# A change to a kernel

A Trainium2 kernel in Tile. Each change is traced through the code before it is run; then its result is given, and at the end why.

## The inputs

From the reference program:

~~~python
D_MODEL = 1024
BATCH = 1
SEQ = 1024
DEPTH = 1
MLA_HEADS = 8
QK_NOPE = 64
QK_ROPE = 32
V_HEAD = 64
Q_LORA = 256
KV_LORA = 128
ROPE_THETA = 10000.0
Q_BLOCK = 128
MLA_WIDTH = MLA_HEADS * V_HEAD
RWKV_HEADS = 8
RWKV_HEAD = 64
RWKV_WIDTH = RWKV_HEADS * RWKV_HEAD
DECAY_LORA = 64
A_LORA = 64
GATE_LORA = 128
GN_EPS = 64e-5
N_BRANCHES = 2
MIX_WIDTH = MLA_WIDTH + RWKV_WIDTH
FFN_HIDDEN = 2816
CONV_WIDTH = 3
NORM_EPS = 1e-6
MLA_COLS = Q_LORA + KV_LORA + QK_ROPE
RWKV_COLS = 3 * RWKV_WIDTH + A_LORA + 2 * DECAY_LORA + 2 * GATE_LORA
GATE_COLS = N_BRANCHES * D_MODEL
IN_COLS = MLA_COLS + RWKV_COLS + GATE_COLS
kernel_name = "hybrid_mla_rwkv7_gated_encoder"
~~~

The reference program's inputs, by name, type and shape:

~~~text
x: float32 [1, 1024, 1024]
positions: int32 [1, 1024]
norm_mix_g: float32 [1, 1024]
w_in: float32 [1, 1024, 4448]
b_gate: float32 [1, 2, 1024]
q_a_norm_g: float32 [1, 256]
kv_a_norm_g: float32 [1, 128]
w_uq: float32 [1, 256, 768]
w_ukv: float32 [1, 128, 1024]
qn_norm_g: float32 [1, 64]
qr_norm_g: float32 [1, 32]
kn_norm_g: float32 [1, 64]
kr_norm_g: float32 [1, 32]
shift_mu: float32 [1, 2, 1984]
w0: float32 [1, 2, 512]
w2: float32 [1, 2, 64, 512]
a0: float32 [1, 512]
a2: float32 [1, 64, 512]
g2: float32 [1, 2, 128, 512]
k_k: float32 [1, 512]
k_a: float32 [1, 512]
r_k: float32 [1, 8, 64]
ln_x_g: float32 [1, 512]
ln_x_b: float32 [1, 512]
w_o: float32 [1, 1024, 1024]
w_merge: float32 [1, 1024, 1024]
norm_ffn_g: float32 [1, 1024]
w_ffn_gate: float32 [1, 1024, 2816]
w_ffn_up: float32 [1, 1024, 2816]
ffn_conv_w: float32 [1, 3, 2816]
ffn_conv_b: float32 [1, 2816]
w_ffn_down: float32 [1, 2816, 1024]
~~~

## The kernel

This version passes the check below. Parts that the changes do not touch are left out, as marked.

~~~python
import math
from contextlib import ExitStack
import numpy as np
import concourse.bass as bass
import concourse.tile as tile
from concourse import mybir
from concourse._compat import with_exitstack
F32 = mybir.dt.float32
R = mybir.dt.float32r
I32 = mybir.dt.int32
AF = mybir.ActivationFunctionType
ALU = mybir.AluOpType
# ... lines 13 to 15 left out
D = 1024
T = 1024
FFN = 2816
NF = FFN // 128
NCH = 16
C = 64
NPAIR = 4
DECAY = math.exp(-0.5)
GN_EPS = 64e-5
EPS = 1e-6
GROUPS = ((0, 6), (6, 12), (12, 17), (17, 22))
C_ID, C_B64, C_ONE, C_CTR, C_B16, C_MF, C_TI = 0, 128, 256, 384, 512, 640, 768
C_FREQ = 1280
C_EPS = 1281
C_GNE = 1282
C_KKB = 1283
NCONST = 1284
# ... lines 33 to 38 stand in the diff
LAG = 4
PROLOGUE = {
    0: ((0, 0, "a0", 9), (0, 0, "a1", 9)), 6: ((0, 0, None, 2),), 7: ((0, 0, None, 2),), 8: ((0, 0, "inv", 9), (0, 1, "b0", 9)),
    10: ((0, 1, "b1", 9),), **{k: ((0, 1, None, 1),) for k in range(14, 20)}, 20: ((0, 1, "sb", 9),), 26: ((0, 0, "u", 9),),
    **{k: ((0, 1, None, 1),) for k in range(28, 32)}, 33: ((1, 0, "a0", 9),),
    38: ((0, 0, "y", 9),), 41: ((0, 0, "t", 9), (1, 0, "a1", 9),),
    **{k: ((1, 0, None, 1),) for k in range(48, 52)}, 52: ((1, 0, "inv", 9),), 60: ((1, 1, "b0", 9),),
}
SLOT = {
    0: ((1, 1, "b1", 9),), **{k: ((1, 1, None, 1),) for k in range(3, 9)}, 9: ((1, 1, "sb", 9),),
    **{k: ((1, 1, None, 1),) for k in range(11, 15)},
    13: ((1, 1, None, 1), (2, 0, "a0", 9), (1, 0, "u", 9)),
    14: ((1, 1, None, 1), (2, 0, "a1", 9),), 15: ((1, 0, "y", 9),), 17: ((1, 0, "t", 9),),
# ... lines 52 to 56 left out
VSPEC = (
    ("gmix", 8), ("bgate", 16), ("mp", 16), ("mn", 16), ("gqa", 2), ("gkva", 1), ("gqn", 1), ("gkn", 1),
    ("gq1", 1), ("gq2", 1), ("gkr", 1), ("w0f", 4), ("w0b", 4), ("a0", 4), ("kk", 4), ("ka", 4), ("rk", 4),
# ... lines 60 to 67 left out
T_CQ, T_CKV, T_L1, T_L2, T_GF, T_GB, T_RKV, T_GATE = 0, 2, 3, 4, 5, 6, 7, 19
NT_IN = 35
@with_exitstack
def block_kernel(ctx: ExitStack, tc: tile.TileContext, a):
    nc = tc.nc
    V, S, G = nc.vector, nc.scalar, nc.gpsimd
    mult, add, sub = ALU.mult, ALU.add, ALU.subtract
    H = (slice(0, 64), slice(64, 128))
    NOSYNC = mybir.DependencyInfo(mybir.DependencyClass.NoSync, mybir.DependencyReason.DATA)
    def pool(name, bufs=1, side="left", space=bass.MemoryType.SB):
        return tc.tile_pool(name=name, bufs=bufs, side=side, space=space, reuse_waits="tile")
    def psum(name, bufs=1, side="left"):
        return tc.tile_pool(name=name, bufs=bufs, side=side, space=PSUM, reuse_waits="tile")
# ... lines 81 to 85 left out
    def act(out, in_, func, **kw):
        name = SETS.get(func)
        if name is None:
            return S.activation(out, in_, func, **kw)
        if name != cur["set"]:
            ld = S.preload_act_table_set(name)
            for g in cur["group"]:
                tc.add_manual_dep(ld.ins, g.ins.name, NOSYNC, reason="table set order")
            if cur["load"] is not None and not cur["group"]:
                tc.add_manual_dep(ld.ins, cur["load"].ins.name, NOSYNC, reason="table set order")
            cur.update(set=name, load=ld, group=[])
        i = S.activation(out, in_, func, **kw)
        tc.add_manual_dep(i.ins, cur["load"].ins.name, NOSYNC, reason="table set order")
        cur["group"].append(i)
        return i
    cst = cp.tile([128, NCONST], F32, name="cst")
    nc.sync.dma_start(cst, a["consts"])
    vec = cp.tile([128, NVEC], F32, name="vec")
    nc.sync.dma_start(vec, a["vecs"])
    ident = cst[:, C_ID:C_ID + 128]
    b64 = cst[:, C_B64:C_B64 + 128]
    ones = cst[:, C_ONE:C_ONE + 128]
    ctr = cst[:, C_CTR:C_CTR + 128]
    b16 = cst[:, C_B16:C_B16 + 128]
    eps = cst[:, C_EPS:C_EPS + 1]
    gneps = cst[:, C_GNE:C_GNE + 1]
    kkb = cst[:, C_KKB:C_KKB + 1]
    def vc(name, i=0, rows=slice(0, 128)):
        o = VOFF[name] + i
        return vec[rows, o:o + 1]
    def dt(name, shape):
        return dr.tile(shape, F32, name=name)
    d_gate = [dt(f"d_gate{j}", [128, T]) for j in range(16)]
    d_gl = [dt(f"d_gl{d}", [128, T]) for d in range(2)]
    d_rw = {q: [dt(f"d_{q}{p}", [128, T]) for p in range(NPAIR)]
            for q in ("r", "v", "kk", "x1", "x2", "s0", "s1", "bo")}
    d_qh = [dt(f"d_qh{h}", [96, T]) for h in range(8)]
    d_ql = [dt(f"d_ql{h}", [96, T]) for h in range(8)]
    d_kh = [dt(f"d_kh{h}", [64, T]) for h in range(8)]
    d_kl = [dt(f"d_kl{h}", [64, T]) for h in range(8)]
    d_krh = dt("d_krh", [32, T])
    d_krl = dt("d_krl", [32, T])
    d_vh = dt("d_vh", [4, 128, 8, 128])
    d_vl = dt("d_vl", [4, 128, 8, 128])
    d_oa = [dt(f"d_oa{p}", [128, T]) for p in range(NPAIR)]
    d_ob = [dt(f"d_ob{p}", [128, T]) for p in range(NPAIR)]
    def halves(n=T):
        return [slice(i, i + 512) for i in range(0, n, 512)]
    def split(x, hi, lo, eng=None):
        S.copy(hi, x)
# ... lines 136 to 146 stand in the diff
        n = len(xs)
        for k, (xh, xl) in enumerate(xs):
            ws = slice(k * 128, (k + 1) * 128)
            for hs in halves():
                nc.tensor.matmul(ps[:, hs], wh[:, ws], xh[:, hs], start=(first and k == 0), stop=False)
                nc.tensor.matmul(ps[:, hs], wh[:, ws], xl[:, hs], start=False, stop=False)
            for hs in halves():
                nc.tensor.matmul(ps[:, hs], wl[:, ws], xh[:, hs], start=False, stop=(last and k == n - 1))
    def mm32(ps, w, x, first=True, last=True):
        for hs in halves():
            nc.tensor.matmul(ps[:, hs], w, x[:, hs], start=first, stop=last)
    def rsqrt_(out, ss, scale, bias):
        act(out, ss, AF.Ln, scale=scale, bias=bias)
        act(out, out, AF.Exp, scale=-0.5)
    scb_ = ExitStack()
    cbp = scb_.enter_context(pool("cbp"))
    smask = cbp.tile([128, 512], F32, name="smask")
    G.memset(smask, 1.0)
    G.memset(smask.rearrange("p (c t) -> p c t", t=C)[:, :, 0:1], 0.0)
# ... lines 166 to 200 stand in the diff
    V.tensor_scalar(c0, c0, -1.0, 1.0, op0=mult, op1=add)
    ka1 = ap_.tile([128, 4], F32, name="ka1")
    oka = VOFF["ka"]
    V.tensor_scalar(ka1, vec[:, oka:oka + 4], -1.0, 1.0, op0=mult, op1=add)
# ... lines 205 to 235 stand in the diff
        V.tensor_scalar(ang, ang, cst[:, C_FREQ:C_FREQ + 1], None, op0=mult)
        magic = 12582912.0
        for dst, off, fin in ((sinT, 0.0, 0.0), (cosT, 0.25, 0.5 * math.pi)):
            kq = tt("kq")
            V.tensor_scalar(kq, ang, 1.0 / (2 * math.pi), off, op0=mult, op1=add)
            V.tensor_scalar(kq, kq, magic, -magic, op0=add, op1=add)
            src = ang
            rest = 2 * math.pi
            for bits in (8, 8, 8, 24):
                if bits == 24:
                    cc = float(np.float32(rest))
                else:
                    m, e = math.frexp(rest)
                    cc = math.ldexp(math.floor(m * 2 ** bits), e - bits)
                rest -= cc
                V.scalar_tensor_tensor(out=dst, in0=kq, scalar=-cc, in1=src, op0=mult, op1=add)
                src = dst
            pi_ = 3.1415925
            if fin:
                V.tensor_scalar(dst, dst, fin, pi_, op0=add, op1=ALU.min)
                V.tensor_scalar(dst, dst, -pi_, None, op0=ALU.max)
# ... lines 257 to 458 stand in the diff
    wk = sb.enter_context(pool("wk"))
    def v3(t):
        return t.rearrange("p (c t) -> p c t", t=C)
    def scb():
# ... lines 463 to 469 stand in the diff
    state = {}
    def half(src):
        t = wk.tile([128, 512], F32, tag="ld", name="ld", bufs=4)
        nc.sync.dma_start(t, src)
        return t
    def dirs(d, t):
        return v3(t if d == 0 else t[:, ::-1])
    def prep_a(p, w, n, q):
        hts = (HT[w], HT[1 - w])
        Pp = wk.tile([128, NCH, C + 1], F32, tag="Pp", name="Pp")
        iP = wk.tile([128, NCH, C], F32, tag="iP", name="iP")
        pin, pex, last = Pp[:, :, 1:65], Pp[:, :, 0:64], Pp[:, :, 64:65]
        G.memset(Pp[:, :, 0:1], 1.0)
        for d in range(2):
            sg = half(d_rw[f"s{d}"][p][:, hts[d]])
            t = sg if d == 0 else sg[:, ::-1]
            V.tensor_tensor_scan(t, smask, t, 0.0, mult, add)
            act(pin[:, DS[d]], dirs(d, sg), AF.Exp, scale=-DECAY)
            act(iP[:, DS[d]], dirs(d, sg), AF.Exp, scale=DECAY)
        pcs = wk.tile([128, NCH], F32, tag="pcs", name="pcs", bufs=3)
        V.tensor_copy(pcs[:, :, None], last)
        q.update(pin=pin, pcs=pcs)
        yield "a0", 0
        BK = wk.tile([128, NCH, 128], F32, tag="BK", name="BK")
        AXk = wk.tile([128, NCH, C], F32, tag="AXk", name="AXk")
        for key, eng, dst, f in (("x1", G, BK[:, :, 0:64], iP), ("kk", V, AXk, pex), ("x2", G, BK[:, :, 64:128], iP)):
            for d in range(2):
                eng.tensor_tensor(out=dst[:, DS[d]], in0=dirs(d, half(d_rw[key][p][:, hts[d]])), in1=f[:, DS[d]], op=mult)
        q.update(BK=BK, AXk=AXk)
        yield "a1", 0
        NM = wk.tile([128, NCH, C], F32, tag="NM", name="NM")
        for c0_ in (0, 8):
            ps = scb()
            p3 = ps.rearrange("p (c t) -> p c t", t=C)
            for c in range(8):
                for h, hs in enumerate(H):
# ... lines 506 to 522 left out
        for s in range(31):
# ... lines 524 to 527 left out
            if s == 0 and "dve" in state:
                tc.add_manual_dep(t.ins, state["dve"].ins.name, NOSYNC, reason="after the recurrence's step")
# ... lines 530 to 534 left out
        for h in range(2):
            for b in range(2):
                i0 = (h * 2 + b) * 32
# ... lines 538 to 551 left out
        ps = scb()
# ... lines 553 to 562 left out
        ps = scb()
# ... lines 564 to 573 left out
    def prep_b(p, w, n, q):
# ... lines 575 to 587 left out
        for c0_ in (0, 8):
            p3 = [scb().rearrange("p (c t) -> p c t", t=C) for _ in H]
            for c in range(8):
                for j in range(2):
                    for h, hs in enumerate(H):
                        js = H[j ^ h]
# ... lines 594 to 598 left out
        for h, hs in enumerate(H):
# ... lines 600 to 627 left out
    def chain(w, q, osb):
# ... lines 629 to 655 left out
        for i in range(8):
            fin = w == 1 and i == 7
            first = w == 0 and i == 0
            ct = ctb()
            for d in range(2):
                for h, hs in enumerate(H):
                    ks = H[1 - h] if first else slice(0, 128)
# ... lines 663 to 699 left out
    def gnorm(p, w, osb):
# ... lines 701 to 703 left out
        for d in range(2):
# ... lines 705 to 707 left out
            bo = wk.tile([128, 512], F32, tag="gbo", name="gbo")
            nc.sync.dma_start(bo, d_rw["bo"][p][:, hs])
            gl = wk.tile([128, 512], F32, tag="ggl", name="ggl")
            nc.sync.dma_start(gl, d_gl[d][:, hs])
            sq = wk.tile([128, 512], F32, tag="gy", name="gsq", bufs=2)
            S.activation(sq, osb[:, d, :], AF.Square)
            yield 0
            ps = scb()
            nc.tensor.matmul(ps, b64, sq, start=True, stop=True)
            rs = wk.tile([128, 512], F32, tag="grs", name="grs")
            rsqrt_(rs, ps, 1.0 / 64, gneps)
            V.scalar_tensor_tensor(out=rs, in0=osb[:, d, :], scalar=vc("lng", p), in1=rs, op0=mult, op1=mult)
            y = wk.tile([128, 512], F32, tag="gy", name="gy", bufs=2)
            V.scalar_tensor_tensor(out=y, in0=rs if d == 0 else rs[:, ::-1], scalar=vc("lnb", p), in1=bo, op0=add, op1=add)
            yield 853
            ps = scb()
            nc.tensor.matmul(ps, g2, gl, start=True, stop=True)
            if w == 0:
                V.tensor_tensor(out=ob[:, hs], in0=ps, in1=y, op=mult)
            else:
                V.tensor_tensor(out=y, in0=ps, in1=y, op=mult)
                G.tensor_tensor(out=ob[:, hs], in0=ob[:, hs], in1=y, op=add)
            yield 853
        if w == 1:
            nc.sync.dma_start(d_ob[p], ob)
    wk0 = sb.enter_context(pool("wk0"))
    wk1_ = []
    units = [(p, w) for p in range(NPAIR) for w in range(2)]
    qs_ = [{} for _ in units]
    preps = [(prep_a(p, w, n, qs_[n]), prep_b(p, w, n, qs_[n])) for n, (p, w) in enumerate(units)]
    def advance(n, part, until=None, count=1):
        cost = 0
        while n < 8 and count > 0:
            x = next(preps[n][part], None)
            if x is None:
                break
            if x[1]:
                count -= 1
            cost += x[1]
# ... lines 747 to 753 stand in the diff
                yield from gates_gen(j, gp)
        for k, _ in enumerate(rest_of_gates()):
            for n, part, until, count in PROLOGUE.get(k, ()):
                advance(n, part, until, count)
    saR.close()
    pv = sb.enter_context(psum("pv", 1, "right"))
    wk1_.append(sb.enter_context(pool("wk1", side="right")))
    at = sb.enter_context(pool("at", side="right"))
    vh, vl = (at.tile([128, 8, 192], R, name=f"v{x}") for x in "hl")
    qk = [(at.tile([128, T], R, name=f"qh{i}"), at.tile([128, T], R, name=f"kh{i}")) for i in range(2)]
    ql, kl = at.tile([128, T], R, name="ql"), at.tile([128, T], R, name="kl")
    for qh, kh in qk:
        nc.sync.dma_start(kh[64:96, :].bitcast(F32), d_krh)
        for hs in halves():
            for t in (qh, kh):
                V.tensor_scalar(t[96:128, hs], smask[96:128, :], 0.0, None, op0=mult)
            V.tensor_scalar(kh[96:97, hs], smask[96:97, :], 0.0, 1.0, op0=mult, op1=add)
    for hs in halves():
# ... lines 772 to 774 left out
    for i in range(2):
        z = smask[:, 0:256].rearrange("p (c t) -> p c t", t=64)
        V.tensor_scalar(vh[:, 4 * i:4 * i + 4, 64:128], z, 0.0, 1.0, op0=mult, op1=add)
        V.tensor_scalar(vl[:, 4 * i:4 * i + 4, 64:128], z, 0.0, None, op0=mult)
    def maxima(h):
        qh, kh = qk[h % 2]
        mx2 = at.tile([128, 8, 2], F32, tag="mx2", name="mx2", bufs=2)
        for qt in range(8):
            for i2, hs in enumerate(halves()):
# ... lines 784 to 786 left out
                yield 213
        mx = at.tile([128, 8], F32, tag="mx", name="mx", bufs=2)
        V.tensor_tensor(out=mx, in0=mx2[:, :, 0], in1=mx2[:, :, 1], op=ALU.max)
# ... lines 790 to 803 left out
        hs = HT[part]
        nc.sync.dma_start(ql[0:96, hs].bitcast(F32), d_ql[h][:, hs])
        nc.sync.dma_start(kl[0:64, hs].bitcast(F32), d_kl[h][:, hs])
    def load_v(p, part):
        ks = slice(4 * part, 4 * part + 4)
        for dst, src in ((vh, d_vh), (vl, d_vl)):
            for i in range(2):
                nc.sync.dma_start(dst[:, ks, 128 * i:128 * i + 64].bitcast(F32), src[p, :, ks, 64 * i:64 * i + 64])
    def attention():
# ... lines 813 to 815 left out
        for part in range(2):
# ... lines 817 to 820 left out
        def values(h, q2, kt, ph, pl):
# ... lines 822 to 824 left out
            qs = HT[q2]
# ... lines 826 to 840 left out
        for h in range(8):
            qh, kh = qk[h % 2]
            nxt = maxima(h + 1) if h < 7 else iter(())
            done = 0
            for q2 in range(2):
                qs = HT[q2]
                for kt in range(8):
                    ks = slice(kt * 128, (kt + 1) * 128)
# ... lines 849 to 862 left out
                    step = q2 * 8 + kt
                    if step == 0 and h < 7:
                        load_h(h + 1)
                    while done < min(18, 18 * (step - 3) // 9):
                        cost += next(nxt, 0)
                        done += 1
                    yield cost
                    if len(late) > LAG:
                        values(*late.pop(0))
                        yield 640
        while late:
            values(*late.pop(0))
            yield 640
# ... lines 876 to 879 left out
    for u, (p, w) in enumerate(units):
# ... lines 881 to 884 left out
        for k, _ in enumerate(chain(w, qs_[u], osb)):
            for dn_, part, until, count in SLOT.get(k, ()):
                spent += advance(u + dn_, part, until, count)
            if gn and k >= GN_AT:
                spent += next(gn, None) or 0
            while spent < total * (k + 1) / 24 and sent < quota:
                x = next(att, None)
                if x is None:
                    break
                sent += x
                spent += x
        if gn:
            for _ in gn:
                pass
        gn = gnorm(p, w, osb)
        next(gn)
    for _ in att:
# ... lines 902 to 911 stand in the diff
    x2 = xp2.tile([128, 8, T], F32, name="x2")
    for j in range(8):
        nc.sync.dma_start(x2[:, j, :], a["xT"][j * 128:(j + 1) * 128, :])
    with ExitStack() as sc2:
        op = sc2.enter_context(pool("op", side="right"))
        oh = op.tile([128, 8, T], R, name="oh")
        ol = op.tile([128, 8, T], R, name="ol")
        yp = sc2.enter_context(pool("yp", side="right"))
        yh = yp.tile([128, 8, T], R, name="yh")
        yl = yp.tile([128, 8, T], R, name="yl")
        for i in range(8):
            t = yp.tile([128, T], F32, tag="gt0", name="ld")
            nc.sync.dma_start(t, (d_oa + d_ob)[i])
            split(t, oh[:, i, :], ol[:, i, :], V)
        for j in range(8):
            acc = []
            for br in range(2):
                wh, wl = wload(a["w_o"][j, :, br * 512:(br + 1) * 512], 512)
                ps = big4()
# ... lines 931 to 937 stand in the diff
            split(acc[0], yh[:, j, :], yl[:, j, :], V)
        for j in range(8):
            wh, wl = wload(a["w_merge"][j], 1024)
            ps = big4()
            mm3(ps, wh, wl, [(yh[:, k, :], yl[:, k, :]) for k in range(8)])
            V.tensor_tensor(out=x2[:, j, :], in0=ps, in1=x2[:, j, :], op=add)
    h2p = ctx.enter_context(pool("h2p", side="right"))
    h2h = h2p.tile([128, 8, T], R, name="h2h")
    h2l = h2p.tile([128, 8, T], R, name="h2l")
    fp = ctx.enter_context(pool("fp", side="right"))
    ss = big4()
    for k in range(8):
        sq = fp.tile([128, T], F32, tag="f0", name="sq2", bufs=2)
        S.activation(sq, x2[:, k, :], AF.Square)
        mm32(ss, ones, sq, k == 0, k == 7)
    rs = fp.tile([128, T], F32, tag="f1", name="rs2", bufs=2)
    rsqrt_(rs, ss, 1.0 / D, eps)
    for k in range(8):
        xn = fp.tile([128, T], F32, tag="f0", name="xn2", bufs=2)
        V.scalar_tensor_tensor(out=xn, in0=x2[:, k, :], scalar=vc("gffn", k), in1=rs, op0=mult, op1=mult)
        split(xn, h2h[:, k, :], h2l[:, k, :], V)
    h2x = [(h2h[:, k, :], h2l[:, k, :]) for k in range(8)]
    sh = fp.tile([128, 6, T], R, name="sh")
    sl = fp.tile([128, 6, T], R, name="sl")
    for gi, (f0, f1) in enumerate(GROUPS):
        for f in range(f0, f1):
            wh, wl = wload(a["w_fg"][f], 1024)
            pg = big4()
            mm3(pg, wh, wl, h2x)
            wh, wl = wload(a["w_fu"][f], 1024)
            pu = big4()
            mm3(pu, wh, wl, h2x)
            cv = fp.tile([128, T], F32, tag="f0", name="cv", bufs=2)
            S.activation(cv, pg, AF.Identity, scale=vc("cw1", f), bias=vc("cb", f))
            V.scalar_tensor_tensor(out=cv[:, 1:], in0=pg[:, :-1], scalar=vc("cw0", f), in1=cv[:, 1:], op0=mult, op1=add)
# ... lines 973 to 978 left out
        for j in range(8):
            wh, wl = wload(a["w_fd"][j, :, f0 * 128:f1 * 128], n * 128)
# ... lines 981 to 1012 left out
def _layout(x):
# ... lines 1014 to 1030 left out
    def sh(m):
        l2 = np.concatenate([m[1664:1728], z])
# ... lines 1033 to 1050 left out
        "w_in": win, "w_uq": _tiles(uq), "w_uk": _tiles(ukv[:, :, 0:64].reshape(128, 512)),
# ... lines 1052 to 1068 left out
~~~

## The check

Each version is built for the chip and then run in the instruction-level simulator with its race detector on. The run must end, and the outputs must be finite and agree with the reference within bounds. A version can fail by a data race, a semaphore race, a deadlock, NaN or inf, wrong values, a read of memory that it has not written, or a refusal by the build. The simulator fills memory that was never written with NaN and refuses most reads of bytes that still belong to an earlier tile. Tile gives a tile its slot at its first write; tiles of one tag take their slots in the order in which the code first writes them, while other ready work may be reordered; a deadlock over slots is found when the kernel is built.

## Change 1, to the kernel above

~~~diff
--- before.py
+++ after.py
@@ -33,6 +33,9 @@
 KK_SHIFT = 22
 SC_BUFS = 2
 NG_A = 8
+XORDER = (("w", 0), ("x", 0), ("x", 1), ("w", 1), ("x", 2), ("x", 3), ("m", 0, 0), ("m", 0, 1), ("m", 1, 0), ("m", 1, 1),
+          ("m", 0, 2), ("m", 1, 2), ("m", 0, 3), ("m", 1, 3), ("x", 4), ("x", 5), ("x", 6), ("x", 7), ("w", 2),
+          *(("m", t, k) for k in range(4, 8) for t in range(2)), *(("m", 2, k) for k in range(8)))
 PE_BUFS = 2
 PH_BUFS = 5
 PL_BUFS = 4
@@ -136,11 +139,11 @@
         (eng or G).tensor_tensor(out=lo, in0=x, in1=hi.bitcast(F32), op=sub)
     wpool = {}
     def wload(src, n, tag="w"):
-        wp = wpool[0]
-        raw = wp.tile([128, n], F32, tag="wraw", name=f"{tag}raw")
+        wp = wpool[tag]
+        raw = wp.tile([128, n], F32, tag=f"{tag}raw", name=f"{tag}raw")
         nc.sync.dma_start(raw, src)
-        hi = wp.tile([128, n], R, tag="whi", name=f"{tag}hi")
-        lo = wp.tile([128, n], R, tag="wlo", name=f"{tag}lo")
+        hi = wp.tile([128, n], R, tag=f"{tag}hi", name=f"{tag}hi")
+        lo = wp.tile([128, n], R, tag=f"{tag}lo", name=f"{tag}lo")
         split(raw, hi, lo)
         return hi, lo
     def mm3(ps, wh, wl, xs, first=True, last=True):
@@ -166,35 +169,85 @@
     TTt = [cbp.tile([128, NCH, C], F32, name=f"TT{d}") for d in range(2)]
     for d in range(2):
         G.memset(TTt[d], 0.0)
+    man = ExitStack()
+    man.enter_context(tc.manual_schedule(engines={mybir.EngineType.PE}))
     saR = ExitStack()
     psA = saR.enter_context(psum("psA", 2, "right"))
     hp = saR.enter_context(pool("hp", side="right"))
-    hh = hp.tile([128, 8, T], R, name="hh")
-    hl = hp.tile([128, 8, T], R, name="hl")
-    wpool[0] = saR.enter_context(pool("wpa", 2, side="right"))
-    def big():
-        return psA.tile([128, T], F32, tag="b2", name="b2")
+    rstd = hp.tile([128, T], F32, name="rstd")
+    hx = [(hp.tile([128, T], R, name=f"hh{k}"), hp.tile([128, T], R, name=f"hl{k}")) for k in range(8)]
+    wpool["w"] = saR.enter_context(pool("wpa", 2, side="right"))
     saL = ExitStack()
     psm = saL.enter_context(psum("psm", 2))
-    def mid():
-        return psm.tile([128, T], F32, tag="m2", name="m2")
+    ap_ = saL.enter_context(pool("ap"))
+    cosT, sinT = (ap_.tile([128, T], F32, name=n) for n in ("cosT", "sinT"))
+    cqh, cql = (ap_.tile([128, 2, T], R, name=n) for n in ("cqh", "cql"))
+    ckh, ckl = (ap_.tile([128, T], R, name=n) for n in ("ckh", "ckl"))
+    l1, l2 = (ap_.tile([128, T], F32, name=n) for n in ("l1", "l2"))
+    a2w = ap_.tile([128, 512], F32, name="a2w")
+    HT = (slice(0, 512), slice(512, 1024))
+    def big():
+        ps = psA.tile([128, T], F32, tag="b2", name="b2")
+        return ps
+    def up1():
+        return psm.tile([128, 512], F32, tag="up", name="up")
+    def ss1():
+        return psm.tile([128, 512], F32, tag="ss", name="ss")
+    def mmk(outs, wh, wl, x, first, last):
+        xh, xl = x
+        for o, hs in zip(outs, HT):
+            nc.tensor.matmul(o, wh, xh[:, hs], start=first, stop=False)
+            nc.tensor.matmul(o, wh, xl[:, hs], start=False, stop=False)
+        for o, hs in zip(outs, HT):
+            nc.tensor.matmul(o, wl, xh[:, hs], start=False, stop=last)
+    cqps = [big(), big()]
+    ckps = [up1(), up1()]
+    first3 = [[cqps[0][:, hs] for hs in HT], [cqps[1][:, hs] for hs in HT], ckps]
     with pool("xp") as xp:
-        xt = xp.tile([128, 8, T], F32, name="xt")
-        ss = mid()
-        for k in range(8):
-            nc.sync.dma_start(xt[:, k, :], a["xT"][k * 128:(k + 1) * 128, :])
-            sq = xp.tile([128, T], F32, tag="xsq", name="xsq", bufs=2)
-            S.activation(sq, xt[:, k, :], AF.Square)
-            mm32(ss, ones, sq, k == 0, k == 7)
-        rstd = xp.tile([128, T], F32, name="rstd")
-        rsqrt_(rstd, ss, 1.0 / D, eps)
-        for k in range(8):
-            xn = xp.tile([128, T], F32, tag="xn", name="xn", bufs=2)
-            V.scalar_tensor_tensor(out=xn, in0=xt[:, k, :], scalar=vc("gmix", k), in1=rstd, op0=mult, op1=mult)
-            split(xn, hh[:, k, :], hl[:, k, :], V)
-    hx = [(hh[:, k, :], hl[:, k, :]) for k in range(8)]
-    ap_ = saL.enter_context(pool("ap"))
+        xt = [xp.tile([128, T], F32, name=f"xt{k}") for k in range(8)]
+        acc = xp.tile([128, T], F32, name="xacc")
+        w3 = {}
+        def wl3(t):
+            w3[t] = wload(a["w_in"][t], 1024)
+        def ld(k):
+            nc.sync.dma_start(xt[k], a["xT"][k * 128:(k + 1) * 128, :])
+            hh, hl = hx[k]
+            S.activation(hh, xt[k], AF.Copy, scale=vc("gmix", k))
+            V.scalar_tensor_tensor(out=hl, in0=xt[k], scalar=vc("gmix", k), in1=hh.bitcast(F32), op0=mult, op1=sub)
+            if k == 0:
+                S.activation(acc, xt[0], AF.Square)
+            else:
+                S.activation(xt[k], xt[k], AF.Square)
+                G.tensor_tensor(out=acc, in0=acc, in1=xt[k], op=add)
+        def mm(t, k):
+            wh, wl = w3[t]
+            ws = slice(k * 128, (k + 1) * 128)
+            mmk(first3[t], wh[:, ws], wl[:, ws], hx[k], k == 0, k == 7)
+        for step in XORDER:
+            if step[0] == "w":
+                wl3(step[1])
+            elif step[0] == "x":
+                ld(step[1])
+            else:
+                mm(step[1], step[2])
+        for hs in HT:
+            ss = ss1()
+            nc.tensor.matmul(ss, ones, acc[:, hs], start=True, stop=True)
+            rsqrt_(rstd[:, hs], ss, 1.0 / D, eps)
     tp = saL.enter_context(pool("tp", 3))
+    wpool["s"] = saL.enter_context(pool("wps", 2))
+    def tt(n, tag="tp", bufs=3, dtype=F32, w=T):
+        return tp.tile([128, w], dtype, tag=tag, name=n, bufs=bufs)
+    RV = ("rt", "kt", "vt", "at")
+    def keep(i, n, dtype=F32):
+        return tt(n, RV[i], 1, dtype)
+    cqs = [keep(i, f"cq{i}") for i in range(2)]
+    for q, ps in zip(cqs, cqps):
+        V.tensor_tensor(out=q, in0=ps, in1=rstd, op=mult)
+    ckv = keep(2, "ckv")
+    for ps, hs in zip(ckps, HT):
+        V.tensor_tensor(out=ckv[:, hs], in0=ps, in1=rstd[:, hs], op=mult)
+    nc.sync.dma_start(a2w, a["w_l1"])
     c0 = ap_.tile([128, 16], F32, name="c0")
     om, on = VOFF["mp"], VOFF["mn"]
     V.tensor_tensor(out=c0, in0=vec[:, om:om + 16], in1=vec[:, on:on + 16], op=add)
@@ -205,31 +258,23 @@
     gqs = ap_.tile([128, 3], F32, name="gqs")
     for i, n in enumerate(("gqn", "gq1", "gq2")):
         V.tensor_scalar(gqs[:, i:i + 1], vc(n), 1.0 / math.sqrt(96.0), None, op0=mult)
-    def tt(n, bufs=None, tag="tp"):
-        return tp.tile([128, T], F32, tag=tag, name=n, bufs=bufs)
-    def inproj(j):
+    def inproj(j, done):
         wh, wl = wload(a["w_in"][j], 1024)
         ps = big()
-        mm3(ps, wh, wl, hx)
-        return ps
+        for k in range(8):
+            ws = slice(k * 128, (k + 1) * 128)
+            mmk([ps[:, hs] for hs in HT], wh[:, ws], wl[:, ws], hx[k], k == 0, k == 7)
+            if k == 7:
+                done(ps)
+            yield 1280
     def shift(ps, i, out):
-        S.activation(out, ps, AF.Identity, scale=c0[:, i:i + 1])
-        V.scalar_tensor_tensor(out=out[:, 1:], in0=ps[:, :-1], scalar=vc("mp", i), in1=out[:, 1:], op0=mult, op1=add)
-        V.scalar_tensor_tensor(out=out[:, :-1], in0=ps[:, 1:], scalar=vc("mn", i), in1=out[:, :-1], op0=mult, op1=add)
-    def normed(tiles, wts, gains, n, outs):
-        ssq = mid()
-        for i, t in enumerate(tiles):
-            sq = tt("sq")
-            S.activation(sq, t, AF.Square)
-            mm32(ssq, wts, sq, i == 0, i == len(tiles) - 1)
-        rs = tt("rs")
-        rsqrt_(rs, ssq, 1.0 / n, eps)
-        for t, g, o in zip(tiles, gains, outs):
-            V.scalar_tensor_tensor(out=o, in0=t, scalar=g, in1=rs, op0=mult, op1=mult)
-    cosT = ap_.tile([128, T], F32, name="cosT")
-    sinT = ap_.tile([128, T], F32, name="sinT")
+        u = tt("u", "u", 2)
+        V.tensor_tensor(out=u, in0=ps, in1=rstd, op=mult)
+        S.activation(out, u, AF.Identity, scale=c0[:, i:i + 1])
+        V.scalar_tensor_tensor(out=out[:, 1:], in0=u[:, :-1], scalar=vc("mp", i), in1=out[:, 1:], op0=mult, op1=add)
+        V.scalar_tensor_tensor(out=out[:, :-1], in0=u[:, 1:], scalar=vc("mn", i), in1=out[:, :-1], op0=mult, op1=add)
     def rotary_tables():
-        posi = tp.tile([128, T], I32, tag="tp", name="posi")
+        posi = tp.tile([128, T], I32, tag="tp", name="posi", bufs=3)
         nc.sync.dma_start(posi, a["pos"].to_broadcast([128, T]))
         ang = tt("ang")
         V.tensor_copy(ang, posi)
@@ -257,202 +302,262 @@
             else:
                 V.tensor_scalar(dst, dst, pi_, -pi_, op0=ALU.min, op1=ALU.max)
             act(dst, dst, AF.Sin)
-    rotary_tables()
-    cqs = []
-    for i in range(2):
-        ps = inproj(T_CQ + i)
-        cq = tt("cq", bufs=3, tag="cq")
-        S.copy(cq, ps)
-        cqs.append(cq)
-    ps = inproj(T_CKV)
-    ckv = tt("ckv", bufs=3, tag="cq")
-    S.copy(ckv, ps)
-    l1 = ap_.tile([128, T], F32, name="l1")
-    l2 = ap_.tile([128, T], F32, name="l2")
-    shift(inproj(T_L1), 0, l1)
-    act(l1[64:128, :], l1[64:128, :], AF.Tanh)
-    shift(inproj(T_L2), 1, l2)
-    act(l2[0:64, :], l2[0:64, :], AF.Tanh)
-    normed(cqs, ones, [vc("gqa", 0), vc("gqa", 1)], 256.0, cqs)
-    cqh = ap_.tile([128, 2, T], R, name="cqh")
-    cql = ap_.tile([128, 2, T], R, name="cql")
-    for i in range(2):
-        split(cqs[i], cqh[:, i, :], cql[:, i, :], V)
-    normed([ckv], ones, [vc("gkva")], 128.0, [ckv])
-    ckh = ap_.tile([128, T], R, name="ckh")
-    ckl = ap_.tile([128, T], R, name="ckl")
-    split(ckv, ckh, ckl, V)
+    def norm_cq():
+        sq = [tt("sq") for _ in range(2)]
+        for i in range(2):
+            S.activation(sq[i], cqs[i], AF.Square)
+        G.tensor_tensor(out=sq[0], in0=sq[0], in1=sq[1], op=add)
+        yield 3
+        rs = tt("rs")
+        for hs in HT:
+            ss = ss1()
+            nc.tensor.matmul(ss, ones, sq[0][:, hs], start=True, stop=True)
+            rsqrt_(rs[:, hs], ss, 1.0 / 256, eps)
+        for i in range(2):
+            V.scalar_tensor_tensor(out=cqs[i], in0=cqs[i], scalar=vc("gqa", i), in1=rs, op0=mult, op1=mult)
+            split(cqs[i], cqh[:, i, :], cql[:, i, :], V)
+        yield 1
+    def norm_ckv():
+        sq = tt("sq")
+        S.activation(sq, ckv, AF.Square)
+        yield 3
+        rs = tt("rs")
+        for hs in HT:
+            ss = ss1()
+            nc.tensor.matmul(ss, ones, sq[:, hs], start=True, stop=True)
+            rsqrt_(rs[:, hs], ss, 1.0 / 128, eps)
+        V.scalar_tensor_tensor(out=ckv, in0=ckv, scalar=vc("gkva"), in1=rs, op0=mult, op1=mult)
+        split(ckv, ckh, ckl, V)
+        yield 1
     def key_rope():
         kro = slice(64, 128)
         sq = tt("sqk")
         S.activation(sq[kro, :], l2[kro, :], AF.Square)
-        ssq = mid()
-        for hs in halves():
-            nc.tensor.matmul(ssq[kro, hs], cst[kro, C_ONE:C_ONE + 64], sq[kro, hs], start=True, stop=True)
+        yield 3
         rs = tt("rsk")
-        rsqrt_(rs[kro, :], ssq[kro, :], 1.0 / 32, eps[kro])
+        for hs in HT:
+            ss = ss1()
+            nc.tensor.matmul(ss[kro], cst[kro, C_ONE:C_ONE + 64], sq[kro, hs], start=True, stop=True)
+            rsqrt_(rs[kro, hs], ss[kro], 1.0 / 32, eps[kro])
         kr = tt("kr")
         V.scalar_tensor_tensor(out=kr[kro, :], in0=l2[kro, :], scalar=vc("gkr", 0, kro), in1=rs[kro, :], op0=mult, op1=mult)
+        yield 1
         A_, B_ = slice(64, 96), slice(96, 128)
-        ka, kb = tt("ka", 2, "hi"), tt("kb", 2, "lo")
+        ka, kb = keep(0, "ka"), keep(1, "kb")
         V.tensor_tensor(out=ka[A_, :], in0=kr[A_, :], in1=cosT[A_, :], op=mult)
         V.tensor_tensor(out=kb[A_, :], in0=kr[B_, :], in1=sinT[B_, :], op=mult)
         V.tensor_tensor(out=ka[A_, :], in0=ka[A_, :], in1=kb[A_, :], op=sub)
         V.tensor_tensor(out=ka[B_, :], in0=kr[B_, :], in1=cosT[B_, :], op=mult)
         V.tensor_tensor(out=kb[B_, :], in0=kr[A_, :], in1=sinT[A_, :], op=mult)
         V.tensor_tensor(out=ka[B_, :], in0=ka[B_, :], in1=kb[B_, :], op=add)
-        krh = tp.tile([128, T], R, tag="tp", name="krh")
-        krl = tp.tile([128, T], R, tag="tp", name="krl")
+        krh, krl = keep(2, "krh", R), keep(3, "krl", R)
         split(ka[kro, :], krh[kro, :], krl[kro, :], V)
         for dst, src in ((d_krh, krh), (d_krl, krl)):
             nc.sync.dma_start(dst[0:16, :], src[64:80, :].bitcast(F32))
             nc.sync.dma_start(dst[16:32, :], src[96:112, :].bitcast(F32))
-    key_rope()
-    a2w = ap_.tile([128, 512], F32, name="a2w")
-    nc.sync.dma_start(a2w, a["w_l1"])
-    w2b = ap_.tile([64, 512], F32, name="w2b")
-    nc.sync.dma_start(w2b, a["w_l2"])
-    def hilo(x):
-        hi = tp.tile([128, T], R, tag="hi", name="hi", bufs=2)
-        lo = tp.tile([128, T], R, tag="lo", name="lo", bufs=2)
-        split(x, hi, lo, V)
-        return hi, lo
+        yield 0
+    def up(ps, wh, wl, xs, hs):
+        n = len(xs)
+        for k, (xh, xl) in enumerate(xs):
+            ws = slice(k * 128, (k + 1) * 128)
+            nc.tensor.matmul(ps, wh[:, ws], xh[:, hs], start=(k == 0), stop=False)
+            nc.tensor.matmul(ps, wh[:, ws], xl[:, hs], start=False, stop=False)
+            nc.tensor.matmul(ps, wl[:, ws], xh[:, hs], start=False, stop=(k == n - 1))
     cqx = [(cqh[:, i, :], cql[:, i, :]) for i in range(2)]
-    def up_q(j):
-        wh, wl = wload(a["w_uq"][j], 256)
-        ps = mid()
-        mm3(ps, wh, wl, cqx)
-        return ps
-    def up_k(j):
-        wh, wl = wload(a["w_uk"][j], 128)
-        ps = mid()
-        mm3(ps, wh, wl, [(ckh, ckl)])
-        return ps
-    def mla_nope(j):
-        for up, g, dh, dl in ((up_q, gqs[:, 0:1], d_qh, d_ql), (up_k, vc("gkn"), d_kh, d_kl)):
-            ps = up(j)
-            o = tt("qn")
-            normed([ps], b64, [g], 64.0, [o])
-            hi, lo = hilo(o)
-            for dst, src in ((dh, hi), (dl, lo)):
-                for i in range(2):
-                    nc.sync.dma_start(dst[2 * j + i][0:64, :], src[64 * i:64 * i + 64, :].bitcast(F32))
+    ckx = [(ckh, ckl)]
+    def hnorm(sq, wts, n, ps, gains, outs):
+        ss = ss1()
+        nc.tensor.matmul(ss, wts, sq, start=True, stop=True)
+        rs = tt("rsh", "hs", 4, w=512)
+        rsqrt_(rs, ss, 1.0 / n, eps)
+        for p_, g, o in zip(ps, gains, outs):
+            V.scalar_tensor_tensor(out=o, in0=p_, scalar=g, in1=rs, op0=mult, op1=mult)
+    def mla_nope(j, isq):
+        xs, src, g, dh, dl = ((cqx, "w_uq", gqs[:, 0:1], d_qh, d_ql), (ckx, "w_uk", vc("gkn"), d_kh, d_kl))[0 if isq else 1]
+        wh, wl = wload(a[src][j], 128 * len(xs), "s")
+        i0 = 0 if isq else 1
+        hi, lo = keep(i0, "hi", R), keep(2 + i0, "lo", R)
+        for hs in HT:
+            ps = up1()
+            up(ps, wh, wl, xs, hs)
+            sq = tt("sqh", "hs", 4, w=512)
+            S.activation(sq, ps, AF.Square)
+            yield 2
+            o = tt("oh", "hs", 4, w=512)
+            hnorm(sq, b64, 64.0, [ps], [g], [o])
+            split(o, hi[:, hs], lo[:, hs], V)
+            yield 1
+        for dst, src in ((dh, hi), (dl, lo)):
+            for i in range(2):
+                nc.sync.dma_start(dst[2 * j + i][0:64, :], src[64 * i:64 * i + 64, :].bitcast(F32))
     def mla_rope():
-        qs = []
-        for i in range(2):
-            ps = up_q(4 + i)
-            q = tt("q1", 3, "cq")
-            S.copy(q, ps)
-            qs.append(q)
-        normed(qs, b16, [gqs[:, 1:2], gqs[:, 2:3]], 32.0, qs)
-        q1, q2 = qs
-        for half, (x, y, op) in enumerate(((q1, q2, sub), (q2, q1, add))):
-            o, t = tt("o"), tt("t")
-            V.tensor_tensor(out=o, in0=x, in1=cosT, op=mult)
-            G.tensor_tensor(out=t, in0=y, in1=sinT, op=mult)
-            V.tensor_tensor(out=o, in0=o, in1=t, op=op)
-            hi, lo = hilo(o)
-            for dst, src in ((d_qh, hi), (d_ql, lo)):
+        ws = [wload(a["w_uq"][4 + i], 256, "s") for i in range(2)]
+        hi, lo = keep(0, "hi", R), keep(1, "lo", R)
+        hi2, lo2 = keep(2, "hi2", R), keep(3, "lo2", R)
+        for hs in HT:
+            sqs, pss = [], []
+            for i in range(2):
+                ps = up1()
+                up(ps, *ws[i], cqx, hs)
+                sq = tt("sqh", "hs", 4, w=512)
+                S.activation(sq, ps, AF.Square)
+                sqs.append(sq)
+                pss.append(ps)
+            G.tensor_tensor(out=sqs[0], in0=sqs[0], in1=sqs[1], op=add)
+            yield 3
+            q1, q2 = (tt("q", "hs", 4, w=512) for _ in range(2))
+            hnorm(sqs[0], b16, 32.0, pss, [gqs[:, 1:2], gqs[:, 2:3]], [q1, q2])
+            for x, y, op, h_, l_ in ((q1, q2, sub, hi, lo), (q2, q1, add, hi2, lo2)):
+                t = tt("t", "ht", 2, w=512)
+                o = tt("o", "ht", 2, w=512)
+                V.tensor_tensor(out=o, in0=x, in1=cosT[:, hs], op=mult)
+                G.tensor_tensor(out=t, in0=y, in1=sinT[:, hs], op=mult)
+                V.tensor_tensor(out=o, in0=o, in1=t, op=op)
+                split(o, h_[:, hs], l_[:, hs], V)
+            yield 2
+        for half, (h_, l_) in enumerate(((hi, lo), (hi2, lo2))):
+            for dst, src in ((d_qh, h_), (d_ql, l_)):
                 for h in range(8):
                     nc.sync.dma_start(dst[h][64 + 16 * half:80 + 16 * half, :], src[16 * h:16 * h + 16, :].bitcast(F32))
     def mla_v():
-        wh, wl = wload(a["w_uv"], 512)
-        for kt in range(0, 8, 2):
-            ps = mid()
-            for j in range(2):
-                ks = slice((kt + j) * 128, (kt + j + 1) * 128)
-                o = ps[:, j * 512:(j + 1) * 512]
-                nc.tensor.matmul(o, ckh[:, ks], wh, start=True, stop=False)
-                nc.tensor.matmul(o, ckl[:, ks], wh, start=False, stop=False)
-                nc.tensor.matmul(o, ckh[:, ks], wl, start=False, stop=True)
-            hi = tp.tile([128, T], R, tag="hi", name="vhi", bufs=2)
-            lo = tp.tile([128, T], R, tag="lo", name="vlo", bufs=2)
-            S.copy(hi, ps)
-            V.tensor_tensor(out=lo, in0=ps, in1=hi.bitcast(F32), op=sub)
+        raw = tt("uvraw", "tp", 3, w=512)
+        nc.sync.dma_start(raw, a["w_uv"])
+        wh, wl = (tt(n, "ht", 2, R, w=512) for n in ("uvh", "uvl"))
+        split(raw, wh, wl)
+        for kt in range(8):
+            if kt % 2 == 0:
+                hi, lo = keep(kt // 2 % 2, "vhi", R), keep(2 + kt // 2 % 2, "vlo", R)
+            ps = up1()
+            ks = slice(kt * 128, (kt + 1) * 128)
+            nc.tensor.matmul(ps, ckh[:, ks], wh, start=True, stop=False)
+            nc.tensor.matmul(ps, ckl[:, ks], wh, start=False, stop=False)
+            nc.tensor.matmul(ps, ckh[:, ks], wl, start=False, stop=True)
+            js = HT[kt % 2]
+            S.copy(hi[:, js], ps)
+            V.tensor_tensor(out=lo[:, js], in0=ps, in1=hi[:, js].bitcast(F32), op=sub)
             for dst, src in ((d_vh, hi), (d_vl, lo)):
-                for j in range(2):
-                    nc.sync.dma_start(dst[:, :, kt + j, :].rearrange("a p c -> p a c"),
-                                      src[:, j * 512:(j + 1) * 512].bitcast(F32).rearrange("p (a c) -> p a c", a=4))
-    def rw_in(p):
-        rt, kt, vt = tt("rt", 1, "rt"), tt("kt", 1, "kt"), tt("vt", 1, "vt")
-        shift(inproj(T_RKV + 3 * p), 4 + p, rt)
-        nc.sync.dma_start(d_rw["r"][p], rt)
-        shift(inproj(T_RKV + 3 * p + 1), 8 + p, kt)
-        shift(inproj(T_RKV + 3 * p + 2), 12 + p, vt)
-        nc.sync.dma_start(d_rw["v"][p], vt)
-        return rt, kt, vt
-    def rw_prep(p, rt, kt, vt):
+                nc.sync.dma_start(dst[:, :, kt, :].rearrange("a p c -> p a c"),
+                                  src[:, js].bitcast(F32).rearrange("p (a c) -> p a c", a=4))
+            yield 0
+    rkv = {}
+    def rw_done(p, q):
+        def done(ps):
+            t = keep(q, "rkv"[q] + "t")
+            shift(ps, 4 + 4 * q + p, t)
+            if q != 1:
+                nc.sync.dma_start(d_rw["rkv"[q]][p], t)
+            rkv[p, q] = t
+        return done
+    def rw_prep(p):
         cs = slice(p * 128, (p + 1) * 128)
-        at = tt("at", 1, "at")
+        w2b = tp.tile([64, 128], F32, tag="w2b", name="w2b", bufs=2)
+        nc.sync.dma_start(w2b, a["w_l2"][:, cs])
+        at = keep(3, "at")
         for dst, wt, src, bias, key in (
             (at, a2w[0:64, cs], l1[0:64, :], vc("a0", p), None),
             (None, a2w[64:128, cs], l1[64:128, :], vc("w0f", p), "s0"),
-            (None, w2b[:, cs], l2[0:64, :], vc("w0b", p), "s1"),
+            (None, w2b, l2[0:64, :], vc("w0b", p), "s1"),
         ):
-            ps = mid()
-            mm32(ps, wt, src)
             if dst is None:
                 dst = tt("sg")
-            act(dst, ps, AF.Sigmoid, bias=bias)
+            for hs in HT:
+                ps = up1()
+                nc.tensor.matmul(ps, wt, src[:, hs], start=True, stop=True)
+                act(dst[:, hs], ps, AF.Sigmoid, bias=bias)
+                yield 0
             if key:
                 nc.sync.dma_start(d_rw[key][p], dst)
+        while (p, 1) not in rkv:
+            yield 0
+        kt = rkv[p, 1]
         sq = tt("sq")
         S.activation(sq, kt, AF.Square, scale=vc("kk", p))
-        ssq = mid()
-        mm32(ssq, b64, sq)
-        nr = tt("nr")
-        V.tensor_scalar(nr, ssq, 1e-24, None, op0=ALU.max)
-        act(nr, nr, AF.Ln, scale=float(2.0 ** KK_SHIFT))
-        act(nr, nr, AF.Exp, scale=-0.5, bias=kkb)
-        kk = tt("kk")
-        V.scalar_tensor_tensor(out=kk, in0=kt, scalar=vc("kk", p), in1=nr, op0=mult, op1=mult)
-        nc.sync.dma_start(d_rw["kk"][p], kk)
-        nb = tt("nb")
-        V.scalar_tensor_tensor(out=nb, in0=at, scalar=-1.0, in1=kk, op0=mult, op1=mult)
-        for h in range(2):
-            nc.sync.dma_start(d_rw[("x1", "x2")[h]][p][H[h], :], nb[H[h], :])
         kf = tt("kf")
         S.activation(kf, at, AF.Identity, scale=vc("ka", p), bias=ka1[:, p:p + 1])
         G.tensor_tensor(out=kf, in0=kf, in1=kt, op=mult)
         for h in range(2):
             nc.sync.dma_start(d_rw[("x2", "x1")[h]][p][H[h], :], kf[H[h], :])
-        rk = tt("rk")
-        V.scalar_tensor_tensor(out=rk, in0=rt, scalar=vc("rk", p), in1=kf, op0=mult, op1=mult)
-        bs = mid()
-        mm32(bs, b64, rk)
+        yield 4
+        nr = tt("nr")
+        for hs in HT:
+            ss = ss1()
+            nc.tensor.matmul(ss, b64, sq[:, hs], start=True, stop=True)
+            V.tensor_scalar(nr[:, hs], ss, 1e-24, None, op0=ALU.max)
+        act(nr, nr, AF.Ln, scale=float(2.0 ** KK_SHIFT))
+        act(nr, nr, AF.Exp, scale=-0.5, bias=kkb)
+        V.scalar_tensor_tensor(out=nr, in0=kt, scalar=vc("kk", p), in1=nr, op0=mult, op1=mult)
+        nc.sync.dma_start(d_rw["kk"][p], nr)
+        V.scalar_tensor_tensor(out=at, in0=at, scalar=-1.0, in1=nr, op0=mult, op1=mult)
+        for h in range(2):
+            nc.sync.dma_start(d_rw[("x1", "x2")[h]][p][H[h], :], at[H[h], :])
+        yield 0
+        while (p, 0) not in rkv:
+            yield 0
+        rk = kf
+        V.scalar_tensor_tensor(out=rk, in0=rkv[p, 0], scalar=vc("rk", p), in1=kf, op0=mult, op1=mult)
+        yield 3
+        while (p, 2) not in rkv:
+            yield 0
         bo = tt("bo")
-        V.tensor_tensor(out=bo, in0=bs, in1=vt, op=mult)
+        for hs in HT:
+            bs = ss1()
+            nc.tensor.matmul(bs, b64, rk[:, hs], start=True, stop=True)
+            V.tensor_tensor(out=bo[:, hs], in0=bs, in1=rkv[p, 2][:, hs], op=mult)
+            yield 0
         nc.sync.dma_start(d_rw["bo"][p], bo)
+    def gate_done(j, gp):
+        def done(ps):
+            for hs in HT:
+                gt = gp.tile([128, 512], F32, tag="gt", name="gt", bufs=1)
+                V.tensor_tensor(out=gt, in0=ps[:, hs], in1=rstd[:, hs], op=mult)
+                nc.sync.dma_start(d_gate[j][:, hs], gt)
+        return done
     def gates_gen(j, gp):
-        wh, wl = wload(a["w_in"][T_GATE + j], 1024)
-        ps = big()
-        for k in range(8):
-            mm3(ps, wh[:, k * 128:(k + 1) * 128], wl[:, k * 128:(k + 1) * 128], hx[k:k + 1], k == 0, k == 7)
-            if k < 7:
-                yield 1280
-        for hs in halves():
-            gt = gp.tile([128, 512], F32, tag="gt", name="gt", bufs=1)
-            S.activation(gt, ps[:, hs], AF.Identity, bias=vc("bgate", j))
-            nc.sync.dma_start(d_gate[j][:, hs], gt)
-        yield 1280
-    def gates(j0, j1, gp):
-        for j in range(j0, j1):
-            for _ in gates_gen(j, gp):
-                pass
+        yield from inproj(T_GATE + j, gate_done(j, gp))
+    def l1_done(ps):
+        shift(ps, 0, l1)
+        act(l1[64:128, :], l1[64:128, :], AF.Tanh)
+    def l2_done(ps):
+        shift(ps, 1, l2)
+        act(l2[0:64, :], l2[0:64, :], AF.Tanh)
+    def gl_done(d):
+        def done(ps):
+            gl = tt("gl")
+            shift(ps, 2 + d, gl)
+            act(gl, gl, AF.Sigmoid)
+            nc.sync.dma_start(d_gl[d], gl)
+        return done
+    def weave(bg, threads, live):
+        threads = [t if isinstance(t, tuple) else (False, t) for t in threads]
+        run, k = [], 0
+        def part():
+            while len(run) < live and threads and not (run and threads[0][0]):
+                run.append([0, threads.pop(0)[1]])
+            for e in run:
+                if e[0] <= k:
+                    x = next(e[1], None)
+                    run.remove(e)
+                    if x is not None:
+                        e[0] = k + x + 1
+                        run.append(e)
+                    return True
+            return False
+        for gen in bg:
+            for _ in gen:
+                k += 1
+                part()
+        while run or threads:
+            k += 1
+            part()
+    weave([inproj(T_L2, l2_done), inproj(T_L1, l1_done)], [norm_cq(), norm_ckv()], 1)
+    rotary_tables()
+    weave([gates_gen(j, tp) for j in range(NG_A)],
+          [mla_nope(j, i) for j in range(NPAIR) for i in (True, False)] + [mla_v(), key_rope(), (True, mla_rope())], 2)
     for p in range(NPAIR):
-        rkv = rw_in(p)
-        rw_prep(p, *rkv)
-        if p == 0:
-            mla_v()
-        if p == 1:
-            mla_rope()
-        mla_nope(p)
-        gates(p * NG_A // 4, (p + 1) * NG_A // 4, tp)
-    for d in range(2):
-        gl = tt("gl")
-        shift(inproj(T_GF + d), 2 + d, gl)
-        act(gl, gl, AF.Sigmoid)
-        nc.sync.dma_start(d_gl[d], gl)
+        bg = [inproj(T_RKV + 3 * p + q, rw_done(p, q)) for q in (1, 0, 2)]
+        if p == NPAIR - 1:
+            bg += [inproj(T_GF + d, gl_done(d)) for d in range(2)]
+        weave(bg, [rw_prep(p)], 1)
     saL.close()
     sb = ExitStack()
     pw = sb.enter_context(psum("pw"))
@@ -463,7 +568,6 @@
         return pw.tile([128, 512], F32, tag="sc", name="sc", bufs=SC_BUFS)
     def ctb():
         return pw.tile([128, 2, C], F32, tag="ct", name="ct", bufs=CT_BUFS)
-    HT = (slice(0, 512), slice(512, 1024))
     DS = (slice(0, 8), slice(8, 16))
     mk = cst[:, C_MF:C_MF + 128]
     mo = mk[:, None, :].to_broadcast([128, 4, 128])
@@ -747,7 +851,6 @@
             if x[0] == until:
                 break
         return cost
-    tc_man = sb.enter_context(tc.manual_schedule(engines={mybir.EngineType.PE}))
     with pool("gp", 1, side="right") as gp:
         def rest_of_gates():
             for j in range(NG_A, 16):
@@ -902,10 +1005,11 @@
         next(gn, None)
     for _ in gn:
         pass
+    man.close()
     sb.close()
     scb_.close()
     psc = ctx.enter_context(psum("psc", 4))
-    wpool[0] = ctx.enter_context(pool("wpc", 2))
+    wpool["w"] = ctx.enter_context(pool("wpc", 2))
     def big4():
         return psc.tile([128, T], F32, tag="b4", name="b4")
     xp2 = ctx.enter_context(pool("xp2"))
@@ -931,7 +1035,7 @@
                 mm3(ps, wh, wl, [(oh[:, 4 * br + k, :], ol[:, 4 * br + k, :]) for k in range(4)])
                 gt = yp.tile([128, T], F32, tag=f"gt{br}", name=f"gt{br}")
                 nc.sync.dma_start(gt, d_gate[8 * br + j])
-                act(gt, gt, AF.Sigmoid)
+                act(gt, gt, AF.Sigmoid, bias=vc("bgate", 8 * br + j))
                 V.tensor_tensor(out=gt, in0=ps, in1=gt, op=mult)
                 acc.append(gt)
             V.tensor_tensor(out=acc[0], in0=acc[0], in1=acc[1], op=add)
~~~

### Trace

1. The hunks, in order.
   - `XORDER`: a build-time order of weight loads ("w"), x loads ("x") and matmuls ("m").
   - `wload`: tags become `{tag}raw/hi/lo`, with the pool chosen by `wpool[tag]`.
   - Front end: PE `manual_schedule` opens early as `man`. `rstd` moves to `hp`, `hh/hl` become eight tile pairs, and `psm` gets tags `up` and `ss` (one bank each, 2 bufs). RMS scaling moves behind the matmuls.
   - `inproj` becomes a generator with a `done` callback; `shift` goes through `u`.
   - MLA and RWKV preparation become generators run by `weave`. The tags `rt/kt/vt/at` (1 buf) are shared through `keep`; new tags are `u`, `hs`, `ht`, `w2b` and `gt`.
   - `HT` moves up, `tc_man` goes, and `man.close()` precedes `sb.close()`.
   - `wpool["w"]` is set for the tail, and the gate bias moves to the Sigmoid.

2. Algebra. `hh` gets x·g by `AF.Copy, scale=vc("gmix", k)`; `hl` gets x·g − hh through `op0=mult, op1=sub`. The product is linear and `rstd` varies only by column, since `ones` sums all partitions, so `ps*rstd` equals the old result. Consumers: `cqs`, `ckv`, `u` in `shift`, and `gt` in `gate_done` each multiply once. The gate bias returns as `bias=vc("bgate", 8 * br + j)` on `d_gate[8 * br + j]`: same index. `acc` is x0² plus seven squares; Square overwrites `xt[k]` only after the reads of it that Tile tracks. Values hold.

3. `XORDER` by hand. w0, x0, x1, w1, x2, x3, then m(0,0)…m(1,3), x4–x7, w2, then k=4..7 for t=0,1, then m(2,0..7). Every m follows its w and x. Does w2 block? Tag `whi` has 2 slots, so w2's first write waits for w0's release after m(0,7), which stands later in the code. The PE instructions up to m(1,7) need only w0, w1 and x, not w2, and the S and G streams are not manual. The first PE user of w2 is m(2,0), behind m(0,7). No cycle.

4. PSUM. `psA` is 2×2 banks, `psm` is 2+2: 8 in all. `cqps` takes 4 banks and `ckps` the two `up` banks, so the interleaved groups of `mmk` each own a bank; the Trainium skill's PSUM page says a `first_mm` clears the whole bank over the written quadrants, and no two open groups meet there. `start` falls on k==0 and `stop` on the last low-part matmul at k==7.

5. New operands. GpSimd work (`acc`, `sqs`, `t`, `kf`) touches SBUF only. Vector reads at most one PSUM tensor: `ps` with `rstd`, `bs` with `rkv`. Copy with a per-partition scale is an ordinary ACTIVATE; the ScalarE page allows scale as a `[128,1]` pointer. Output to R rounds as `split`'s copy does. `ss[kro]` keeps output and input on partitions 64–127.

6. `weave` over the gates, live=2. T (isq) uses `rt`,`vt`; F uses `kt`,`at`. T runs at k=1, 4, 6, 9 and ends at 11; F at 2, 5, 7, 10 and ends at 12. The next pair starts at 13, so T' never starts while T is open. `up` has two slots, one per thread; each is freed by `hnorm`, whose PE matmul precedes the next `up` in PE order. `hs`: at most sq, rs and o per thread, and each old sq is freed by an earlier `ss` matmul. Fourth pair: T3 ends at 47, `mla_v` joins the list at 48 while F3 ends, and `key_rope` joins at 49.

7. Could `mla_v` and `key_rope` lock on the `keep` tags? `mla_v` runs kt=0 at 49, kt=1..3 at 51–53 and kt=4 at 55; `key_rope` runs at 50, 54 and 56. At 56 `ka` wants `rt`, held by the half-filled `vhi` of kt=4, whose release needs kt=5, later in the code. kt=5 needs an `up` slot, `ckh` and the held tile, nothing of `key_rope`. The last part of `key_rope` has no PE instruction, so PE order does not chain them, and other ready Vector work may pass. `vhi` of kt=6 waits for `kb`, which waits for `ka`, which waits for kt=5: it ends there. `mla_rope` is flagged True and starts only with `run` empty, so `ht` (uvh, uvl) is free by then.

8. `rw_prep`, p=3, the fullest case. kt is done at k=8, r at 16, v at 24; `sq`,`kf` near 8–9, `nr` about 14, `rk` after 16, `bo` from 24, and `gl` first at 32. Tag `tp` has 3 slots; at the peak kf, nr and bo live. The `while (p, q) not in rkv` loops end, because `done` runs inside the background pass. In-place `rk=kf` follows DMA reads that Tile tracks. `at` is negated only after `kf` read it. The x1/x2 halves match the old mapping.

9. Lifetimes. `xp` closes before `tp` opens; `cqs` over the old xp bytes waits for those releases, and its operand `rstd` already follows `acc`. `rstd`, `hx`, `psA` and `wpa` live until `saR.close()`, so the late gates still find them; eight yields per gate, as before, keep `PROLOGUE` aligned. `kro` rows of `rs`, `kr` and `krh` are written before they are read; the two DMAs read only rows 64–79 and 96–111.

10. Space at the fullest front point, bytes. cst 5136; vec about 768 (part of VSPEC is left out); smask and TT 10240; ap 43008 + about 128; tp: 16384 (keep) + 12288 + 8192 (u) + 8192 (hs) + 4096 (ht) + 1024 (w2b) + 2048 (gt) = 52224; wps 6144; hp 69632; wpa 24576. Total about 211856, against 208 KiB = 212992: about 1.1 KiB free. It fits on printed lines, though the limit is only approximate. Later, `hp` is 4096 larger while `wk` stands; that sum cannot be formed from the printed lines.

11. Activation-set order. `act` chains sets in code order and PE follows code order; the forward slot waits that meet a live thread (step 7) contain no `act`. No loop forms.

12. Weighing. No certain fault emerged. The riskiest new access is `ka` into `rt` during `mla_v`, closed by the last part of `key_rope` issuing no PE work. What remains is SBUF space, about 1 KiB from the edge, and the unseen `wk` total. The forecast is a pass, with a build refusal as the main alternative.

Verdict before the run: it passes the check (chance of passing: 76 in 100).

### Result

The version passed the check.

## Why change 1 passed

A near version deadlocked:

~~~text
DeadlockException: Deadlock detected!
Tile w2b_2230 (needed by I-2231, InstDMACopy from kernel.py::454) is waiting for a slot of tag 'w2b' (without tag= or offset=, a tile's tag is its name) of pool 'tp' (bufs=2); all of that tag's slots are held by w2b_1746, w2b_1988.
Tile whi_1829 (needed by I-1831, InstTensorCopy from kernel.py::138) is waiting for a slot of tag 'whi' (without tag= or offset=, a tile's tag is its name) of pool 'wpa' (bufs=2); all of that tag's slots are held by whi_1516, whi_1735.
[cut]
~~~

From that version to this one:

~~~diff
--- before.py
+++ after.py
@@ -529,9 +529,9 @@
         return done
     def weave(bg, threads, live):
-        threads = list(threads)
+        threads = [t if isinstance(t, tuple) else (False, t) for t in threads]
         run, k = [], 0
         def part():
-            while len(run) < live and threads:
-                run.append([0, threads.pop(0)])
+            while len(run) < live and threads and not (run and threads[0][0]):
+                run.append([0, threads.pop(0)[1]])
             for e in run:
                 if e[0] <= k:
@@ -550,14 +550,8 @@
             k += 1
             part()
-    def mla():
-        yield norm_cq()
-        yield norm_ckv()
-        for j in range(NPAIR):
-            yield mla_nope(j, True)
-            yield mla_nope(j, False)
     weave([inproj(T_L2, l2_done), inproj(T_L1, l1_done)], [norm_cq(), norm_ckv()], 1)
     rotary_tables()
     weave([gates_gen(j, tp) for j in range(NG_A)],
-          [mla_nope(j, i) for j in range(NPAIR) for i in (True, False)] + [mla_v(), key_rope(), mla_rope()], 2)
+          [mla_nope(j, i) for j in range(NPAIR) for i in (True, False)] + [mla_v(), key_rope(), (True, mla_rope())], 2)
     for p in range(NPAIR):
         bg = [inproj(T_RKV + 3 * p + q, rw_done(p, q)) for q in (1, 0, 2)]
~~~

The place that could most easily break is the pairing of `mla_rope` with another thread. Tag `up` has two slots (`psum("psm", 2)`). `mla_rope` fills both in its first part (`pss`) and frees them only after its `yield 3`, through the `hnorm` reads, which wait for a later PE matmul.

Unflagged, `key_rope` ends at k=58 and `mla_rope` joins at 59. The order becomes `mla_v` kt=6 at 59, the first part of `mla_rope` at 60, and `mla_v` kt=7 at 61. The kt=7 matmul needs an `up` slot. Its release needs `mla_rope`'s `ss` matmul, which comes behind kt=7 in the fixed PE order, so the two wait on each other for ever.

`not (run and threads[0][0])` with `(True, mla_rope())` holds it back until `run` is empty, at k=62; alone, its `ss` matmul precedes its next `up`.

The message prints `w2b` and `whi` waiters and is cut; they are likely loads blocked behind the stopped PE, and the `up` pair is not shown. The removed `mla()` is not called in the printed call. The deciding rule, manual PE order against slot release, comes from the code. Tile found this while building, so nothing reached a chip.

The trace in hindsight. The forecast was right. Step 7 decided it with "starts only with `run` empty", but gave `ht` as the reason. Unflagged, the `ht` writes of `mla_rope` would come at k=64, after `mla_v` ends at 62; the resource at stake was `up`. Step 6's "one per thread" fits `mla_nope`; the need of `mla_rope` for both slots was never counted.

Step 8 is false in "at the peak kf, nr and bo live": the last uses of `nr` are issued at k=13, and `bo` is first written at 24. The three at k=13 are `sq`, `kf` and `nr`, still three slots. Step 1 is false in listing `gt` among the new tags: the old `gates_gen` already had `tag="gt"` with `bufs=1`.

The total of step 10 recounts to 211856 and rested on left-out `VSPEC` lines; the pass settles that doubt and the unseen `wk` sum.

To carry over. When generators are interleaved under a fixed PE order, count the PSUM slots each one holds across a yield; one that holds all slots until its own later matmul must not run beside another user of that tag.
